# A change to a kernel

A Trainium2 kernel in Tile. Each change is traced through the code before it is run; then its result is given, and at the end why.

## The inputs

From the reference program:

~~~python
D_MODEL = 1024
BATCH = 1
SEQ = 1024
DEPTH = 2
GRID_W = 64
CTX_LEN = 256
N_ATT_HEADS = 4
ATT_HEAD_DIM = 64
ATT_V_DIM = 2 * ATT_HEAD_DIM
QK_WIDTH = N_ATT_HEADS * 2 * ATT_HEAD_DIM
ATT_WIDTH = N_ATT_HEADS * ATT_V_DIM
CONV_WIDTH = D_MODEL // 4
CONV_WIDTH_K = 3
FOURIER_WIDTH = D_MODEL // 4
FOURIER_GROUPS = 4
FOURIER_GROUP_DIM = FOURIER_WIDTH // FOURIER_GROUPS
MIX_WIDTH = ATT_WIDTH + CONV_WIDTH + FOURIER_WIDTH
IN_WIDTH = 2 * QK_WIDTH + ATT_WIDTH + 3 * CONV_WIDTH + FOURIER_WIDTH
SPLITS = (QK_WIDTH, 2 * QK_WIDTH, 2 * QK_WIDTH + ATT_WIDTH,
          2 * QK_WIDTH + ATT_WIDTH + CONV_WIDTH,
          2 * QK_WIDTH + ATT_WIDTH + 2 * CONV_WIDTH,
          2 * QK_WIDTH + ATT_WIDTH + 3 * CONV_WIDTH)
D_FF = 4 * D_MODEL
Q_BLOCK = 128
ROPE_BASE = 10000.0
LN_EPS = 1e-5
RMS_EPS = 1e-5
DEEPNORM_ALPHA = (2 * DEPTH) ** 0.25
DEEPNORM_BETA = (8 * DEPTH) ** -0.25
kernel_name = "hymba_diffattn_conv_fnet_deepnorm_trunk"
def setup_inputs(seed: int = 0) -> dict:
    key = jax.random.key(seed)
    ks = jax.random.split(key, 20)
    f32 = jnp.float32
    D = D_MODEL
    x = jax.random.normal(ks[0], (BATCH, SEQ, D), f32)
    c = jax.random.normal(ks[1], (BATCH, D), f32)
    ctx = jax.random.normal(ks[2], (BATCH, CTX_LEN, D), f32)
    c_ctx = jax.random.normal(ks[3], (D,), f32)
    w_mod = jax.random.normal(ks[4], (DEPTH, D, 6 * D), f32) * D ** -0.5
    b_mod = jax.random.normal(ks[5], (DEPTH, 6 * D), f32) * 0.02
    col_scale = jnp.ones((IN_WIDTH,), f32).at[2 * QK_WIDTH:2 * QK_WIDTH + ATT_WIDTH].set(DEEPNORM_BETA)
    w_in = jax.random.normal(ks[6], (DEPTH, D, IN_WIDTH), f32) * D ** -0.5 * col_scale
    diff_lambda = jax.random.normal(ks[7], (DEPTH, 4, ATT_HEAD_DIM), f32) * 0.1
    subln_w = 1.0 + 0.02 * jax.random.normal(ks[8], (DEPTH, ATT_V_DIM), f32)
    conv_w = jax.random.normal(ks[9], (DEPTH, CONV_WIDTH_K, CONV_WIDTH), f32) * CONV_WIDTH_K ** -0.5
    conv_b = jax.random.normal(ks[10], (DEPTH, CONV_WIDTH), f32) * 0.02
    w_out = jax.random.normal(ks[11], (DEPTH, MIX_WIDTH, D), f32) * MIX_WIDTH ** -0.5 * DEEPNORM_BETA
    ln1_g = 1.0 + 0.02 * jax.random.normal(ks[12], (DEPTH, D), f32)
    ln1_b = 0.02 * jax.random.normal(ks[13], (DEPTH, D), f32)
    w_up = jax.random.normal(ks[14], (DEPTH, D, D_FF), f32) * D ** -0.5 * DEEPNORM_BETA
    w_down = jax.random.normal(ks[15], (DEPTH, D_FF, D), f32) * D_FF ** -0.5 * DEEPNORM_BETA
    ln2_g = 1.0 + 0.02 * jax.random.normal(ks[16], (DEPTH, D), f32)
    ln2_b = 0.02 * jax.random.normal(ks[17], (DEPTH, D), f32)
    return {"x": x, "c": c, "ctx": ctx, "c_ctx": c_ctx, "w_mod": w_mod, "b_mod": b_mod,
            "w_in": w_in, "diff_lambda": diff_lambda, "subln_w": subln_w, "conv_w": conv_w,
            "conv_b": conv_b, "w_out": w_out, "ln1_g": ln1_g, "ln1_b": ln1_b, "w_up": w_up,
            "w_down": w_down, "ln2_g": ln2_g, "ln2_b": ln2_b}
def setup_inputs(seed=0):
    import zlib
    import numpy as np
    out = dict(_drawn_inputs(seed))
    spreads = {}
    factors = {'b_mod': 2.808, 'diff_lambda': 3.539, 'subln_w': 8.0, 'conv_b': 8.0}
    for name, (base, spread) in spreads.items():
        noise = np.random.default_rng([zlib.crc32(name.encode()), seed]).standard_normal(out[name].shape)
        drawn = base * np.exp(spread * noise) if base else spread * noise
        out[name] = __import__('jax').numpy.asarray(drawn.astype(out[name].dtype))
    for name, factor in factors.items():
        out[name] = (out[name] * factor).astype(out[name].dtype)
    return out
~~~

## The kernel

This version passes the check below. Parts that the changes do not touch are left out, as marked.

~~~python
import math
import numpy as np
import concourse.bacc as bacc
import concourse.bass as bass
import concourse.tile as tile
from concourse import mybir
from concourse.bass_utils import run_bass_kernel_spmd
F32 = mybir.dt.float32
F32R = mybir.dt.float32r
AF = mybir.ActivationFunctionType
ALU = mybir.AluOpType
AX = mybir.AxisListType
PSUM = bass.MemoryType.PSUM
DRAM = bass.MemoryType.DRAM
D = 1024
SEQ = 1024
CTX = 256
TOK = SEQ + CTX
DEPTH = 2
NH = 4
FF = 4096
KT = D // 128
NFF = FF // 128
ALPHA = (2 * DEPTH) ** 0.25
SCALE = 64 ** -0.5
LN_EPS = 1e-5
# ... lines 27 to 48 left out
FL = 2
# ... lines 50 to 69 left out
NPL = 2
# ... lines 71 to 77 left out
    wm = a["w_mod"]
# ... lines 79 to 102 left out
    half = 32
# ... lines 104 to 133 left out
class Prog:
# ... lines 135 to 141 left out
        self.wsrc, self.wrdy, self.wraw = [], [], []
# ... lines 143 to 151 left out
    def s5(self, dt=F32, shape=(128, 1280)):
        return self.sp.tile(list(shape), dt, tag="s5", bufs=self.N5, name=self.nm("a"))
    def s4(self, dt=F32, shape=(128, 1024)):
        return self.s4p.tile(list(shape), dt, tag="s4", bufs=self.N4, name=self.nm("b"))
    def t5(self, dt=F32, shape=(128, 1280)):
        return self.s4p.tile(list(shape), dt, tag="t5", bufs=12, name=self.nm("t"))
    def mw(self):
        return self.s4p.tile([128, 2, 256], F32, tag="mw", bufs=2, name=self.nm("w"))
# ... lines 160 to 173 left out
    def sm(self, shape, dt=F32, bufs=4, tag=None):
        tag = tag or "sm" + "x".join(map(str, shape))
        return self.cp.tile(list(shape), dt, tag=tag, bufs=bufs, name=self.nm("c"))
    def cst(self, shape, dt=F32):
        n = self.nm("k")
        return self.cp.tile(list(shape), dt, tag=n, bufs=1, name=n)
    def p3(self):
        t = self.pp.tile([128, 3, 512], F32, tag="p3", bufs=2, name=self.nm("p"))
        return t.rearrange("p a b -> p (a b)")
    def p2(self):
        return self.pp.tile([128, 2, 512], F32, tag="p2", bufs=4, name=self.nm("q"))
    def p1(self):
        return self.pp.tile([128, 512], F32, tag="p1", bufs=self.NP1, name=self.nm("q"))
    def dr(self, shape, dt=F32):
        n = self.nm("d")
        return self.dp.tile(list(shape), dt, tag=n, bufs=1, name=n)
    def load(self, dst, src):
        if dst.dtype == F32R:
            dst = dst.bitcast(F32)
        self.last_load = self.nc.sync.dma_start(dst, src).ins
# ... lines 194 to 197 left out
    def lo(self, out, x, hi, eng=None):
        (eng or self.nc.vector).tensor_tensor(out, x, hi, op=ALU.subtract)
    def mm3(self, out, lh, ll, rh, rl, start, stop, on=False):
        mm = self.nc.tensor.matmul
        mm(out, lh, rh, start=start, stop=False, skip_group_check=on)
        mm(out, lh, rl, start=False, stop=False, skip_group_check=on)
        mm(out, ll, rh, start=False, stop=stop, skip_group_check=on)
# ... lines 205 to 231 left out
        self.mhalf = self.cst([128, 10])
        nc.vector.memset(self.mhalf, -0.5)
        self.sT = self.cst([128, KT, 2])
        nc.scalar.activation(self.sT, c, AF.Exp, scale=-1.0)
# ... lines 236 to 244 left out
        self.grow = {}
# ... lines 246 to 261 left out
        sm = self.cst([128, 2, 2])
        nc.vector.reduce_sum(sm, pr, axis=AX.X)
# ... lines 264 to 275 left out
        acc = {}
        def job(q, kt):
            cs = slice(256 * q, 256 * q + 256)
            def load():
                w = self.mw()
                with self.tc.issue_after(self.anchor):
                    self.load(w, self.a["wmr"][idx, :, kt:kt + 2, cs])
                return w
# ... lines 284 to 307 left out
        for load, run in self.mod_jobs(idx):
# ... lines 309 to 318 left out
        for i, (_, run) in enumerate(jobs):
# ... lines 320 to 327 left out
        ps = self.tailp()
# ... lines 329 to 349 left out
    def fold(self, l, which, lc, ch, vecs):
        nc = self.nc
        A = self.sm([128, 2, KT], bufs=4, tag="fold")
# ... lines 353 to 358 left out
    def first_xmod(self):
        nc = self.nc
        X, raw, wm, pm, rs = [], {}, {}, {}, {}
# ... lines 362 to 414 left out
        PS = [[(s0, a[:, 0:512]), (s1, a[:, 512:1024])],
# ... lines 416 to 418 left out
        W = []
# ... lines 420 to 454 left out
        raw = self.s4(F32, shape)
        self.load(raw, src)
        hi = self.s4(F32R, shape)
        lo = (los or self.s4)(F32R, shape)
# ... lines 459 to 461 left out
    def pre(self, X, groups, per, ahead=0):
        ws = [self.wget() for _ in range(2)]
        self.wq_fill(ahead)
        ps = [None, None]
# ... lines 466 to 480 left out
        wh, wl = self.wrdy.pop(0)
        ps = self.p3()
# ... lines 483 to 508 left out
        hi, lo = self.hl_out.pop(0)
# ... lines 510 to 515 left out
        hi, lo = self.s5(F32R), self.s5(F32R)
# ... lines 517 to 521 left out
    def vproj(self, X, l, pair):
# ... lines 523 to 525 left out
        for t in range(TOK // 128):
            ps = self.p1()
            sl = slice(128 * t, 128 * t + 128)
            for kt in range(KT):
                xh, xl = X[kt]
                wh, wl = w[kt // 4]
# ... lines 532 to 567 left out
    def fourier1(self, f, n):
# ... lines 569 to 573 left out
        R = self.s5(F32, [128, 10, 128])
# ... lines 575 to 597 left out
        hi = self.s5(F32R, [128, 10, 128])
        lo = self.s5(F32R, [128, 10, 128])
# ... lines 600 to 629 left out
    def fourier2(self, b, n):
        nc = self.nc
        P = n // 256
# ... lines 633 to 638 left out
        hi, lo = self.comps[b]
# ... lines 640 to 651 left out
        def s2(k):
# ... lines 653 to 655 left out
            for i in range(2):
                r = 2 * k + i
                sl = slice(128 * r, 128 * r + 128)
# ... lines 659 to 700 left out
    def in_proj(self, X, l, PS=None):
        with self.tc.manual_schedule():
            self.in_steps(X, l, PS)
    def in_steps(self, X, l, PS):
# ... lines 705 to 720 left out
        def tail():
# ... lines 722 to 822 left out
        for _ in bg:
# ... lines 824 to 839 left out
    def head_load(self, h, l):
# ... lines 841 to 843 left out
        Q, K = [], []
# ... lines 845 to 856 left out
    def att_S(self, h, qb, keys, p):
        nc = self.nc
        Q, K = self.heads[h]
# ... lines 860 to 862 left out
        ps = self.p3()
# ... lines 864 to 870 left out
    def att_C(self, l, h, b, sums):
        nc = self.nc
        Q, K = self.heads[h]
        qs = slice(SEQ + 128 * b, SEQ + 128 * b + 128)
        ks = slice(SEQ, TOK)
        ps = self.p3()
# ... lines 877 to 883 left out
        S = [sums[:, 8 + b:9 + b], self.sm([128, 1], bufs=12)]
# ... lines 885 to 958 left out
        ps = self.p1()
# ... lines 960 to 973 left out
        for _ in range(Y2):
# ... lines 975 to 988 left out
        hi = self.s5(F32R)
        lo = self.s5(F32R)
        self.hl[h] = hi, lo
# ... lines 992 to 1001 left out
        hi, lo = self.hl[3]
# ... lines 1003 to 1017 left out
    def attention_steps(self, l):
# ... lines 1019 to 1023 left out
        st = {}
# ... lines 1025 to 1044 left out
        self.hl = {}
        O = self.out_proj_setup(l)
        v1(V1[0])
        for i in range(N + LAG + 1):
            T = []
            k = i - LAG
            if 0 <= k < N:
# ... lines 1052 to 1055 left out
                T = [self.att_T(E, Ec and Ec[0], st["aT", kh, kqb], kb, g) for g in range(3)]
# ... lines 1057 to 1062 left out
            if i < N:
# ... lines 1064 to 1068 left out
                S = [sums[:, qb + b:qb + b + 1], self.sm([128, 1], bufs=12)]
# ... lines 1070 to 1124 left out
            if 0 <= k < N:
# ... lines 1126 to 1128 left out
                elif kh and kqb == FQ[0] * 2:
                    tails.append(self.att_fin(l, kh - 1, *st["h", kh - 1]))
# ... lines 1131 to 1134 left out
        self.hl[3] = self.s5(F32R), self.s5(F32R)
        fin = self.att_last(l, *st["h", NH - 1])
        O.start2()
        for j, k in enumerate(FE[1:]):
            next(fin, None)
# ... lines 1140 to 1144 left out
        for _ in fin:
            pass
        self.mt_store(3, *self.hl[3], TOK if l == 0 else SEQ)
# ... lines 1148 to 1150 left out
        return O.finish()
    def stats(self, st):
        nc = self.nc
        mv = self.sm([128, 2], bufs=4, tag="mv")
# ... lines 1155 to 1163 stand in the diff
        self.load(t, ap.to_broadcast([128, D]))
        return t
    def to_T(self, ys, A, B, v, X, t0):
        nc = self.nc
        w = 128 * len(ys)
        keep = None
        for kp in range(KT // 2):
            if keep:
                self.nc.sync.dma_start(*keep)
            pt = self.p1()
            tmp = self.s4(F32, [128, 512])
            for k in range(2):
                kt = 2 * kp + k
                for i, y in enumerate(ys):
                    nc.tensor.transpose(pt[:, w * k + 128 * i:w * k + 128 * i + 128],
                                        y[:, 128 * kt:128 * kt + 128], self.ident)
            for k in range(2):
                kt = 2 * kp + k
                hi, lo = X[kt]
                sl = slice(t0, t0 + w)
                pk = pt[:, w * k:w * k + w]
                tk = tmp[:, w * k:w * k + w]
                nc.scalar.activation(hi[:, sl], pk, AF.Identity, bias=B[:, v, kt:kt + 1],
                                     scale=A[:, v, kt:kt + 1])
# ... lines 1188 to 1190 left out
                else:
                    nc.scalar.activation(tk, pk, AF.Identity, bias=B[:, v, kt:kt + 1],
                                         scale=A[:, v, kt:kt + 1])
# ... lines 1194 to 1200 left out
    def out_proj_setup(self, l):
        nc = self.nc
        n = TOK if l == 0 else SEQ
        T = n // 128
        W, ld, gs, X2, xr, ys, s6, P = {}, {}, {}, [], {}, {}, {}, {}
        st = {}
        self.yn = {}
        self.XF = self.dr([KT, 128, SEQ if l else TOK])
        def mload(t, parts):
            sl = slice(128 * t, 128 * t + 128)
# ... lines 1211 to 1215 left out
        def rload(t):
            if t < T:
                if t in (0, 9):
                    v = int(t > 8)
                    gs[v] = self.bcast(self.grow[(l, 2, v)], self.s5(F32, [128, D]))
                xr[t] = self.s4()
                self.load(xr[t], self.xres[t])
        def raff(t):
            if l and t < T:
                nc.gpsimd.tensor_tensor(xr[t], xr[t], st["lg"], op=ALU.mult)
                nc.gpsimd.tensor_tensor(xr[t], xr[t], st["lb"], op=ALU.add)
        def mms(t, c, kts):
# ... lines 1228 to 1233 left out
            sl = slice(128 * t, 128 * t + 128)
# ... lines 1235 to 1261 left out
        def evac(t, c):
            if c == 0:
                ys[t] = self.s4()
                s6[t] = self.sm([128, 2, 6], bufs=3)
            h = slice(c, c + 512)
            nc.vector.tensor_tensor(ys[t][:, h], P.pop((t, c)), gs[int(t >= 8)][:, h], op=ALU.mult)
# ... lines 1268 to 1291 left out
        def turn(t):
            work.append(self.to_T([ys.pop(t), ys.pop(t + 1)], *st["AB"], int(t >= 8), X2, 128 * t))
# ... lines 1294 to 1347 left out
        self.X2d = {t: self.dr([128, D]) for t in range(T)}
# ... lines 1349 to 1351 left out
            def load():
                if q not in G:
                    G[q] = [[self.ma() for _ in range(2)]
                            for _ in range(2)]
                    for i in range(2):
                        c = slice(512 * q + 256 * i, 512 * q + 256 * i + 256)
                        for j in range(2):
                            self.load(G[q][j][i], self.a["lnr"][l, j:j + 1, c].to_broadcast([128, 256]))
                w = self.mw()
                self.load(w.rearrange("p a b -> p (a b)"), self.yn[t][:, cs])
                return w
# ... lines 1363 to 1388 left out
    def mlp_blocks(self, X2, l):
        nc = self.nc
        T, HB = SEQ // 128, SEQ // 2
        NG = (NFF // 2 - NPL) // 2
        act, v, g = nc.scalar, nc.vector, nc.gpsimd
        self.gs, self.wraw = {}, []
# ... lines 1395 to 1398 left out
        def back(k=1):
# ... lines 1400 to 1413 left out
        def sum_add(k):
# ... lines 1415 to 1423 left out
        def sum_split(k):
# ... lines 1425 to 1431 left out
        def plain(f, tasks):
            wh, wl = self.wrdy.pop(0)
            ps = self.p3()
            h = 0
            for c in (0, 512):
                for k0 in (0, 4):
                    for kt in range(k0, k0 + 4):
                        xh, xl = X2[kt]
                        self.mm3(ps[:, c:c + 512], wh[:, kt], wl[:, kt], xh[:, c:c + 512], xl[:, c:c + 512],
                                 kt == 0, kt == KT - 1)
                    for q in tasks.get(h, ()):
                        q()
                    h += 1
            return plain_evac(f, ps)
        ready = self.ready
        st = [plain_evac(f, ready[f]) for f in range(2)]
# ... lines 1448 to 1452 left out
        P = lambda fn, *a: (lambda: fn(*a))
# ... lines 1454 to 1464 left out
        NP = NFF // 2
        R, F, U, W = {}, {}, {}, {}
        seq = [(NPL, 1), (NPL, 2), (NPL + 1, 1), (NPL + 1, 2)]
# ... lines 1468 to 1471 left out
        def wload(p):
            if p < NP:
                R[p] = [self.s4(F32, [128, KT, 128]) for _ in range(2)]
                for i in range(2):
                    self.load(R[p][i], self.a["wu"][l, 2 * p + i])
        def wsum(n):
# ... lines 1478 to 1494 left out
        def whi(n):
            if n < N:
                F[n] = [y[:, HB:SEQ].rearrange("p (k f) -> p k f", k=4) for y in X2[n % 4]]
                act.copy(F[n][0], W[n])
        def wlo(n):
            if n < N:
                self.lo(F[n][1], W.pop(n), F[n][0])
# ... lines 1502 to 1507 left out
        Q, H, todo = {}, {}, []
# ... lines 1509 to 1511 left out
        def evac(n):
            p, i = seq[n]
            a, b, c = Q[p]
            if i == 1:
                H[p] = [self.s5(F32, [128, 2, HB]) for _ in range(2)]
            q, r = H[p][:2]
            y = None
            if i in (1, 6):
                act.copy(q[:, int(i == 6)], a)
            elif i == 7:
                act.copy(r[:, 1], a)
                y = r[:, 1]
                return lambda: v.tensor_tensor(y, c, y, op=ALU.add), lambda: square(y)
            elif i == 2:
                y = q[:, 0]
                v.tensor_tensor(y, b, y, op=ALU.add)
            elif i == 4:
                act.activation(r[:, 0], a, AF.Relu)
                return None, lambda: act.activation(r[:, 0], r[:, 0], AF.Square)
            elif i == 3:
                y = q[:, 1]
                v.tensor_tensor(y, c, y, op=ALU.add)
                Q.pop(p)
            return None, None if y is None else (lambda: square(y))
# ... lines 1536 to 1559 left out
        down = self.down_blocks(l, NG)
# ... lines 1561 to 1588 left out
        for _ in bg:
# ... lines 1590 to 1593 left out
        for _ in down:
            pass
    def mlp_blocks0(self, X2, l):
        nc = self.nc
        n = TOK
        T, HB, Q2 = n // 128, n // 2, n // 4
        NG = (NFF // 2 - NPL) // 2
        act, v, g = nc.scalar, nc.vector, nc.gpsimd
        self.gs, self.wraw = {}, []
# ... lines 1603 to 1611 left out
        def tail():
# ... lines 1613 to 1617 left out
        def back(k=1):
# ... lines 1619 to 1632 left out
        def sum_add(k):
# ... lines 1634 to 1642 left out
        def sum_split(k):
# ... lines 1644 to 1649 left out
        WP = {}
# ... lines 1651 to 1654 left out
        def pconv(f):
# ... lines 1656 to 1658 left out
            act.copy(hi, raw)
            self.lo(lo, raw, hi)
            WP[f] = hi, lo
        def plain(f, tasks):
            wh, wl = WP.pop(f)
            ps = self.p3()
            h = 0
            for c, w in chunks(n):
                for k0 in (0, 4):
                    for kt in range(k0, k0 + 4):
                        xh, xl = X2[kt]
                        self.mm3(ps[:, c:c + w], wh[:, kt], wl[:, kt], xh[:, c:c + w], xl[:, c:c + w],
                                 kt == 0, kt == KT - 1)
                    for q in tasks.get(h, ()):
                        q()
                    h += 1
            return plain_evac(f, ps)
        B = {1: lambda k: [y[:, :HB] for y in X2[k]],
             2: lambda k: [y[:, :HB] for y in X2[k + 4]],
             3: lambda k: [y[:, HB:] for y in X2[k + 4]],
             5: lambda k: [y[:, :HB] for y in TS[k][0]],
             6: lambda k: [y[:, HB:] for y in TS[k][0]],
             7: lambda k: [y[:, :HB] for y in TS[k][1]],
# ... lines 1682 to 1691 stand in the diff
                R[p] = [self.s4(F32, [128, KT, 128]) for _ in range(2)]
                for i in range(2):
                    self.load(R[p][i], self.a["wu"][l, 2 * p + i])
        def wsum(n):
            if n >= N:
                return
            p, i = seq[n]
# ... lines 1699 to 1703 left out
            elif i == 6:
                v.tensor_tensor(U[p][:, 1], U[p][:, 0], a11, op=ALU.subtract)
            elif i == 7:
                v.tensor_tensor(a21, a11, a21, op=ALU.subtract)
            elif i == 3:
                v.tensor_tensor(a12, a12, U[p][:, 1], op=ALU.subtract)
# ... lines 1710 to 1716 stand in the diff
                self.lo(F[n][1], W.pop(n), F[n][0])
        def prod(n, o, start):
            hi, lo = F.pop(n)
            i = seq[n][1]
            for h in range(2):
                c = slice(Q2 * h, Q2 * h + Q2)
                for k in range(4):
                    xh, xl = B[i](k)
                    self.mm3(o[:, h, :Q2], hi[:, k], lo[:, k], xh[:, c], xl[:, c], start and k == 0, k == 3, not start)
        Q, H = {}, {}
# ... lines 1727 to 1730 left out
        def evac(n):
            p, i = seq[n]
            ps = Q[p][i][:, :, :Q2]
            h = H.setdefault(p, {})
            y = None
            if i == 1:
                h["q"] = self.t5(F32, [128, 2, HB])
            if i == 7:
                h["r"] = self.t5(F32, [128, 2, HB])
            if i in (1, 6):
                act.copy(two(h["q"][:, int(i == 6)]), ps)
            elif i == 7:
                y = h["r"][:, 1]
                act.copy(two(y), ps)
                c = Q[p][5][:, :, :Q2]
                return lambda: v.tensor_tensor(two(y), c, two(y), op=ALU.add), lambda: square(y)
            elif i == 2:
                y = h["q"][:, 0]
                v.tensor_tensor(two(y), ps, two(y), op=ALU.add)
            elif i == 4:
                y = h["r"][:, 0]
                act.activation(two(y), ps, AF.Relu)
                Q.pop(p)
                return None, lambda: act.activation(y, y, AF.Square)
            elif i == 3:
                y = h["q"][:, 1]
                v.tensor_tensor(two(y), ps, two(y), op=ALU.add)
            return None, None if y is None else (lambda: square(y))
        def hsums(p, k):
            h = H[p]
            q, r = h["q"], h["r"]
            if k == 0:
                h["s"], h["t"] = self.t5(F32, [128, 2, HB]), self.t5(F32, [128, 2, HB])
            s, t = h["s"], h["t"]
            o, x, y, op = ((s[:, 0], q[:, 1], r[:, 1], ALU.add), (t[:, 0], q[:, 0], q[:, 1], ALU.subtract),
                           (s[:, 1], s[:, 0], q[:, 0], ALU.subtract), (t[:, 1], r[:, 0], s[:, 1], ALU.subtract))[k]
            v.tensor_tensor(o, x, y, op=op)
        def hstore(p):
            h = H.pop(p)
            n = p - NPL
# ... lines 1771 to 1774 left out
        P = lambda fn, *a: (lambda: fn(*a))
        ready = self.ready
        praw(2)
        praw(3)
        st = [plain_evac(f, ready[f]) for f in range(2)]
        pconv(2)
        sum_load(0)
# ... lines 1782 to 1797 stand in the diff
            q = Q.setdefault(p, {})
            q[i] = q[{6: 1, 7: 1, 4: 1, 3: 5}[i]] if i in (6, 7, 4, 3) else self.p2()
            prod(k, q[i], i in (1, 2, 5))
            nxt = evac(k)
            whi(k + 3)
# ... lines 1803 to 1808 stand in the diff
            post = nxt[1]
            if k == 0:
                st[3]()
            if p > NPL and i in (5, 6):
                hsums(p - 1, 0 if i == 5 else 2)
# ... lines 1814 to 1827 stand in the diff
            while tails or self.tailq:
                tail()
# ... lines 1830 to 1836 stand in the diff
        self.sbuf(20)
        for _ in down:
            pass
    def down_blocks(self, l, NG):
        nc = self.nc
        n = SEQ if l else TOK
        T, HB, NB = n // 128, n // 2, D // 2
        act, v, g = nc.scalar, nc.vector, nc.gpsimd
        TH = T // 2
# ... lines 1846 to 1850 left out
        seq = [(n, i) for n in range(NG) for i in order]
        prods = [(n, i, t) for n in range(NG) for i, t in steps]
        acc = [None] * T
        RW, RH, FW, FH, TT = {}, {}, {}, {}, {}
        def wload(n, j, m):
            if n < NG:
                f = 2 * NPL + 4 * n
                RW[n, j, m] = (self.s4 if n or l else self.s5)(F32, [128, 2, NB])
                self.load(RW[n, j, m], self.a["wd"][l, f:f + 4].rearrange("(e j) p d -> j p e d", j=2)
                          [j][:, :, NB * m:NB * m + NB])
# ... lines 1861 to 1863 left out
        def form(n, i):
            w = lambda j, m: RW[n, j, m]
            if i == 5:
                TT[n, 1] = self.s5(F32, [128, 2, NB])
                (g if n else v).tensor_tensor(TT[n, 1], w(0, 1), w(0, 0), op=ALU.subtract)
                x = TT[n, 1]
            elif i == 6:
                TT[n, 2] = self.s5(F32, [128, 2, NB])
                g.tensor_tensor(TT[n, 2], w(1, 1), TT[n, 1], op=ALU.subtract)
                x = TT[n, 2]
            elif i == 7:
                g.tensor_tensor(w(0, 1), w(1, 1), w(0, 1), op=ALU.subtract)
                x = w(0, 1)
            elif i == 4:
                g.tensor_tensor(w(1, 0), w(1, 0), TT[n, 2], op=ALU.subtract)
# ... lines 1879 to 1882 left out
            FH[n, i] = hh, hl = self.s5(F32R, [128, 2, HB]), self.s5(F32R, [128, 2, HB])
            act.copy(hh, h)
            yield
            FW[n, i] = wh, wl = self.s5(F32R, [128, 2, NB]), self.s5(F32R, [128, 2, NB])
# ... lines 1887 to 1893 stand in the diff
            c = slice(128 * t, 128 * t + 128)
            for e in range(2):
                self.mm3(ps, hh[:, e, c], hl[:, e, c], wh[:, e], wl[:, e], start and e == 0, e == 1, not start)
        to = {1: (0, 0), 5: (1, 1), 6: (0, 1), 3: (0, 1), 7: (1, 1), 2: (0, 0), 4: (1, 0)}
# ... lines 1898 to 1908 left out
        for n in range(NG):
            for x in loads:
                flat.append((lambda n=n, x=x: wload(n, *x[2:])) if x[0] == "w" else (lambda n=n, x=x: hload(n, x[1])))
# ... lines 1912 to 1925 left out
        f = form(*seq[0])
        next(f)
        yield
        next(f)
        for _ in f:
            pass
        yield
# ... lines 1933 to 1938 stand in the diff
        xr = {}
        self.acc = acc
        gate = lambda t: self.gs[int(t >= 8)][:, :D]
        def rload(t):
            if t < T:
                xr[t] = self.s5()
                self.load(xr[t][:, :D], self.X2d[t])
        def fold(t):
            if t < T:
                y = acc[t]
# ... lines 1949 to 1973 stand in the diff
            HR.append(raw[:, :n])
        def hconv():
            raw = HR.pop(0)
            hi, lo = self.s5(F32R), self.s5(F32R)
            act.copy(hi[:, :n], raw)
            self.lo(lo[:, :n], raw, hi[:, :n], g)
            H.append((hi, lo))
        def hl(f):
            hraw(f)
            hconv()
        def gload(v=0):
            self.gs[v] = self.bcast(self.grow[(l, 5, v)], self.s5()[:, :D])
        n = SEQ if l else TOK
        N = len(prods)
        P = lambda fn, *a: (lambda: fn(*a))
        if l:
            tail = [[gload], [P(wl, 0)], [P(wl, 1), wm], [P(wl, 2), wm], [P(wl, 3), wm],
                    [wm, P(rload, 0), P(rload, 1)], [P(hl, 0), P(hl, 1)], [P(fold, 0), P(hl, 2), P(fold, 1)],
# ... lines 1992 to 1999 stand in the diff
            while len(evq) > k or any(e[1] is bank for e in evq):
                a, ps, first = evq.pop(0)
                if first:
                    act.copy(a, ps)
# ... lines 2004 to 2009 stand in the diff
                    pass
                j = k // TH + 2
                fm = iter(())
                if j < len(seq):
                    loads_to(11 * seq[j][0] + need[seq[j][1]] + 4)
# ... lines 2015 to 2027 stand in the diff
            if k == 7 and l:
                self.later()
        evac(0)
        if l:
            self.lastW = W
# ... lines 2033 to 2054 stand in the diff
    def wload(self):
        if self.wsrc:
            src, shape, _ = self.wsrc.pop(0)
            raw = self.s4(F32, shape)
            self.load(raw, src)
            self.wraw.append(raw)
    def wconv(self, eng=None, late=False):
        if self.wraw:
            raw = self.wraw.pop(0)
            hi, lo = self.s4(F32R, raw.shape), self.s4(F32R, raw.shape)
            self.nc.scalar.copy(hi, raw)
            self.wlo = lambda: self.lo(lo, raw, hi, eng)
            if not late:
                self.wlo()
            self.wrdy.append((hi, lo))
    def finish_last(self, l, H, lo, banks, pre):
        nc = self.nc
        T = SEQ // 128
        lg = self.bcast(self.a["lnr"][l, 2:3])
        lb = self.bcast(self.a["lnr"][l, 3:4])
        W = self.lastW
        P = {}
        halves = (slice(0, 512), slice(512, 1024))
        def mm(t, c, r):
            sl = slice(128 * t, 128 * t + 128)
            if (t, c) not in P:
                P[t, c] = banks[(2 * t + c // 512) % 8]
            for i in r:
# ... lines 2083 to 2092 stand in the diff
        def fin2(t):
            nc.vector.tensor_tensor(o[t], o[t], lb, op=ALU.add)
            self.store(self.out[128 * t:128 * t + 128], o.pop(t))
        st, o = {}, {}
        for t in range(T):
            pre(t)
            y = self.acc[t]
            s6 = self.sm([128, 2, 6], bufs=3)
# ... lines 2101 to 2104 left out
            for k, c in enumerate((0, 512)):
                mm(t, c, range(3, 4) if t == 0 else range(4))
                nc.vector.tensor_tensor(y[:, c:c + 512], P.pop((t, c)), y[:, c:c + 512], op=ALU.add)
                nc.vector.bn_stats(s6[:, k], y[:, c:c + 512])
                if k == 0 and t:
                    fin1(t - 1)
                if k == 0 and t > 1:
# ... lines 2112 to 2126 stand in the diff
    def finish(self, l):
        with self.tc.manual_schedule():
            return self.finish_steps(l)
    def finish_steps(self, l):
# ... lines 2131 to 2182 stand in the diff
            for i, kt in enumerate(kts):
                for j in range(nt):
                    nc.tensor.transpose(pt[:, w * i + 128 * j:w * i + 128 * j + 128],
                                        self.acc[t0 + j][:, 128 * kt:128 * kt + 128], self.ident)
            v = int(t0 >= 8)
            sl = slice(128 * t0, 128 * t0 + w)
            for i, kt in reversed(list(enumerate(kts))):
                hi, lo = X[kt]
                pk = pt[:, w * i:w * i + w]
                s, b = A[:, v, kt:kt + 1], B[:, v, kt:kt + 1]
                if kt % 2:
                    nc.vector.tensor_scalar(tmp[:, i], pk, s, b, op0=ALU.mult, op1=ALU.add)
                else:
                    nc.scalar.activation(tmp[:, i], pk, AF.Identity, bias=b, scale=s)
                    nc.scalar.activation(hi[:, sl], pk, AF.Identity, bias=b, scale=s)
                    self.lo(lo[:, sl], tmp[:, i], hi[:, sl], nc.gpsimd)
            for i, kt in enumerate(kts):
                if kt % 2:
                    hi, lo = X[kt]
                    nc.scalar.copy(hi[:, sl], tmp[:, i])
                    self.lo(lo[:, sl], tmp[:, i], hi[:, sl], nc.gpsimd)
        def part(i, kt, c, w):
            wh, wl = F[i]
# ... lines 2206 to 2230 stand in the diff
        for kt in range(FO, KT):
            seq += [(1, kt - FO), (0, kt)]
        seq += [(1, kt) for kt in range(KT - FO, KT)]
        for kt in range(KT):
            for i, k in seq[2 * kt:2 * kt + 2]:
                part(i, k, 0, 512)
            if kt >= FT:
                turn(4, 4, (kt - FT,), self.p1())
        for kt in range(KT):
            if kt < FT:
                turn(4, 4, (KT - FT + kt,), self.p1())
            for i in range(2):
                part(i, kt, 512, 512)
            if kt % 2 == 1:
                turn(8, 2, (kt - 1, kt), self.p1())
            if kt == 0:
                self.wload()
        self.wconv()
# ... lines 2249 to 2251 left out
        self.ready = [[(slice(0, SEQ), p[:, :SEQ])] for p in ps]
        return X
def build(nc, a, out, upto=99):
    Prog.N5 = 25
    with tile.TileContext(nc, schedule_with_timeline_sim=True) as tc:
        with tc.tile_pool(name="cp", bufs=1) as cp, tc.tile_pool(name="sp", bufs=1) as sp, \
             tc.tile_pool(name="dp", bufs=1, space=DRAM) as dp:
            P = Prog(nc, tc, a, out, (cp, sp, dp))
            with tc.manual_schedule():
                P.setup()
                X, PS = P.first_xmod()
            P.xres = {t: a["xn"][128 * t:128 * t + 128] for t in range(10)}
            step = 0
            for l in range(DEPTH):
                for f in (lambda: P.in_proj(X, l, P.ready if l else PS), lambda: P.attention(l), lambda: None,
# ... lines 2267 to 2270 left out
                    if step % 5 == 1:
                        X2 = r
                    if step % 5 == 4:
                        X = r
# ... lines 2275 to 2287 left out
~~~

## The check

Each version is built for the chip and then run in the instruction-level simulator with its race detector on. The run must end, and the outputs must be finite and agree with the reference within bounds. A version can fail by a data race, a semaphore race, a deadlock, NaN or inf, wrong values, a read of memory that it has not written, or a refusal by the build. The simulator fills memory that was never written with NaN and refuses most reads of bytes that still belong to an earlier tile. Tile gives a tile its slot at its first write; tiles of one tag take their slots in the order in which the code first writes them, while other ready work may be reordered; a deadlock over slots is found when the kernel is built.

## Change 1, to the kernel above

~~~diff
--- before.py
+++ after.py
@@ -1155,9 +1155,10 @@
         nc.vector.bn_aggr(mv, st)
         r = self.sm([128, 1], bufs=12)
         nc.vector.tensor_scalar(r, mv[:, 1:2], LN_EPS, None, op0=ALU.add)
+        m = self.sm([128, 1], bufs=12)
+        nc.vector.tensor_scalar(m, mv[:, 0:1], -1.0, None, op0=ALU.mult)
         nc.gpsimd.tensor_tensor(r, r, self.mhalf[:, 0:1], op=ALU.pow)
-        m = self.sm([128, 1], bufs=12)
-        nc.vector.scalar_tensor_tensor(m, mv[:, 0:1], -1.0, r, op0=ALU.mult, op1=ALU.mult)
+        nc.gpsimd.tensor_tensor(m, m, r, op=ALU.mult)
         return r, m, mv[:, 0:1]
     def bcast(self, ap, t=None):
         t = self.s4() if t is None else t
@@ -1682,10 +1683,11 @@
              4: lambda k: [y[:, HB:] for y in TS[k][1]]}
         NP = NFF // 2
         R, F, U, W = {}, {}, {}, {}
-        seq = [(NPL, 1), (NPL, 2)]
-        for p in range(NPL, NP):
-            seq += [(p, 5), (p, 6)] + [(p, 2)] * (p > NPL) + [(p, 7), (p, 3)]
-            seq += [(p + 1, 1)] * (p < NP - 1) + [(p, 4)]
+        a, b = NPL, NPL + 1
+        seq = [(a, 1), (a, 2), (b, 1), (a, 5), (a, 6), (b, 2), (a, 7), (a, 3), (a, 4)]
+        seq += [(b, 5), (b, 6), (b + 1, 1), (b, 7), (b, 3), (b, 4)]
+        for p in range(b + 1, NP):
+            seq += [(p, 5), (p, 6), (p, 2), (p, 7)] + [(p + 1, 1)] * (p < NP - 1) + [(p, 3), (p, 4)]
         N = len(seq)
         def wload(p):
             if p < NP:
@@ -1710,7 +1712,12 @@
             W[n] = {1: a11, 2: a12, 3: a12, 4: a22, 7: a21}[i] if i not in (5, 6) else U[p][:, i - 5]
         def whi(n):
             if n < N:
-                F[n] = [y[:, HB:HB + 512].rearrange("p (k f) -> p k f", k=4) for y in X2[n % 4]]
+                if n < 2:
+                    y = self.t5(F32R)
+                    y = y[:, :512], y[:, 512:1024]
+                else:
+                    y = [y[:, HB:HB + 512] for y in X2[n % 4]]
+                F[n] = [x.rearrange("p (k f) -> p k f", k=4) for x in y]
                 act.copy(F[n][0], W[n])
         def wlo(n):
             if n < N:
@@ -1782,16 +1789,13 @@
         st.append(plain(2, {0: [P(sum_add, 0), P(pconv, 3)], 1: [st[0], P(sum_load, 1), P(sum_split, 0)],
                             2: [st[1], P(wload, NPL), P(sum_add, 1)], 3: [P(sum_split, 1), P(sum_load, 2), back],
                             4: [P(sum_add, 2), back], 5: [P(sum_split, 2), P(sum_load, 3)]}))
-        st.append(plain(3, {0: [P(sum_add, 3)], 1: [P(sum_split, 3), st[2], P(wload, NPL + 1)], 2: [back], 3: [back],
-                            4: [back], 5: [back]}))
+        st.append(plain(3, {0: [P(sum_add, 3)], 1: [P(sum_split, 3), P(wload, NPL + 1), P(wsum, 0), P(wsum, 1)], 2: [lambda: st[2](), back], 3: [back],
+                            4: [P(whi, 0), P(wlo, 0)], 5: [P(whi, 1), P(wlo, 1)]}))
         self.psum(0)
         self.tailp = lambda: self.p2().rearrange("p a b -> p (a b)")
-        for n_ in range(4):
+        for n_ in range(2, 4):
             wsum(n_)
-        for n_ in range(3):
-            whi(n_)
-        for n_ in range(2):
-            wlo(n_)
+        whi(2)
         down = self.down_blocks(l, NG)
         post = None
         for k, (p, i) in enumerate(seq):
@@ -1803,6 +1807,8 @@
             wlo(k + 2)
             if nxt[0]:
                 nxt[0]()
+            if i == 3:
+                wload(p + 2)
             wsum(k + 4)
             if post:
                 post()
@@ -1814,14 +1820,12 @@
                 hsums(p - 1, 1 if i == 5 else 3)
             if i == 6 and p > NPL:
                 hstore(p - 1)
-            if i == 3:
-                wload(p + 2)
             if i == 7:
                 tail()
             if i == 4:
                 tail()
             back(BKU[i])
-            if p == NP - 1 and i in (2, 7, 3):
+            if p == NP - 1 and i in (6, 2, 7, 3, 4):
                 next(down)
         post()
         for _ in bg:
@@ -1830,7 +1834,6 @@
         self.flush_bg()
         while tails:
             tail()
-        next(down)
         for k in range(4):
             hsums(NP - 1, k)
         hstore(NP - 1)
@@ -1887,7 +1890,7 @@
             act.copy(wh, x)
             self.lo(hl, h, hh)
             yield
-            self.lo(wl, x, wh, g)
+            self.lo(wl, x, wh, g if n or l else v)
         def prod(n, i, t, ps, start):
             hh, hl = FH[n, i]
             wh, wl = FW[n, i]
@@ -1933,6 +1936,8 @@
         loads_to(7 if l else 6)
         for _ in form(*seq[1]):
             pass
+        if l == 0:
+            yield
         self.psum(8)
         bk = {"x": [self.p1() for _ in al], "y": [self.p1() for _ in range(8 - TH)]}
         W, H, S, HR = [], [], [], []
@@ -1949,25 +1954,24 @@
                 g.tensor_tensor(y, y, gate(t), op=ALU.mult)
                 v.scalar_tensor_tensor(y, xr.pop(t)[:, :D], ALPHA, y, op0=ALU.mult, op1=ALU.add)
                 rload(t + 2)
-        def fold_late(t):
-            if t < T:
-                g.tensor_tensor(acc[t], acc[t], gate(t), op=ALU.mult)
-            if t >= FL:
-                y = acc[t - FL]
-                v.scalar_tensor_tensor(y, xr.pop(t - FL)[:, :D], ALPHA, y, op0=ALU.mult, op1=ALU.add)
-                rload(t - FL + 2)
         def wl(f):
             raw = self.s5()
             self.load(raw[:, :D], self.a["wd"][l, f])
             S.append(raw[:, :D])
-        def wm(scale=True):
+        def wm():
             raw = S.pop(0)
-            if scale:
-                g.tensor_tensor(raw, raw, gate(0), op=ALU.mult)
+            g.tensor_tensor(raw, raw, gate(0), op=ALU.mult)
             hi, lo = self.s4(F32R), self.s4(F32R)
             act.copy(hi, raw)
             self.lo(lo, raw, hi)
             W.append((hi, lo))
+        def whi():
+            hi, lo = self.s4(F32R), self.s4(F32R)
+            act.copy(hi, S[0])
+            W.append((hi, lo))
+        def wlo():
+            hi, lo = W[-1]
+            self.lo(lo, S.pop(0), hi)
         def hraw(f):
             raw = self.s5()
             self.load(raw[:, :n], self.HL[f])
@@ -1992,8 +1996,9 @@
                     [P(hl, 3), P(fold, 2), P(fold, 3)]]
             tail = {N - 4 * (9 - a) + b: f for a, fs in enumerate(tail) for b, f in enumerate(fs)}
         else:
-            tail = {-16: P(wl, 0), -13: P(wl, 1), -12: P(wm, False), -10: P(hraw, 0), -9: P(wm, False), -8: P(hraw, 1),
-                    -7: hconv, -6: gload, -5: hconv, -4: P(gload, 1), -3: P(rload, 0), -2: P(rload, 1)}
+            tail = {-20: P(wl, 0), -18: P(wl, 1), -16: whi, -15: wlo, -14: P(wl, 2), -13: whi, -12: wlo,
+                    -11: P(hraw, 0), -10: whi, -9: wlo, -8: hconv, -7: P(hraw, 1), -6: P(wl, 3), -5: hconv,
+                    -4: P(hraw, 2), -3: P(hraw, 3), -2: hconv, -1: whi}
             tail = {N + k: f for k, f in tail.items()}
         evq = []
         def evac(k, bank=None):
@@ -2004,6 +2009,7 @@
                 else:
                     v.tensor_tensor(a, ps, a, op=ALU.add)
         fm = iter(())
+        lag = 2 if l else 1
         for k, (n_, i, t) in enumerate(prods):
             if k % TH == 0:
                 for _ in fm:
@@ -2015,13 +2021,13 @@
                     fm = form(*seq[j])
             b, w = where(i, t)
             ps = bk[b][w]
-            evac(2, ps)
+            evac(lag, ps)
             prod(n_, i, t, ps, i in (1, 5, 2))
             r, c = to[i]
             if acc[t + TH * r] is None:
                 acc[t + TH * r] = self.s4()
             evq.append((acc[t + TH * r][:, NB * c:NB * c + NB], ps, n_ == 0 and first.get(i) == (r, c)))
-            evac(2)
+            evac(lag)
             next(fm, None)
             if k in tail:
                 tail[k]()
@@ -2033,22 +2039,13 @@
             self.finish_last(l, H, lambda: None, bk["x"] + bk["y"], lambda t: fold(t + 4))
             yield
             return
-        tasks = {0: [P(hraw, 2), P(wl, 2)], 1: [P(wl, 3)], 2: [hconv, P(hraw, 3)], 3: [wm], 4: [hconv], 5: [wm],
-                 T - 1: [P(fold_late, T + i) for i in range(FL)]}
-        for t in range(T):
-            c = slice(128 * t, 128 * t + 128)
-            for m in range(2):
-                ps = (bk["x"] + bk["y"])[(2 * t + m) % 8]
-                evac(2, ps)
-                d = slice(NB * m, NB * m + NB)
-                for e in range(2):
-                    self.mm3(ps, H[e][0][:, c], H[e][1][:, c], W[e][0][:, d], W[e][1][:, d], e == 0, e == 1)
-                evq.append((acc[t][:, d], ps, False))
-            evac(0)
-            fold_late(t)
-            for f in tasks.get(t, ()):
-                f()
-        self.lastW, self.lastH = W[2:], H[2:]
+        wlo()
+        gload(0)
+        hconv()
+        rload(0)
+        rload(1)
+        gload(1)
+        self.lastW, self.lastH, self.xr = W, H, xr
         self.psum(2)
         self.tailp = self.p1
         yield
@@ -2083,10 +2080,8 @@
                 self.mm3(P[t, c], H[i][0][:, sl], H[i][1][:, sl], W[i][0][:, c:c + 512], W[i][1][:, c:c + 512],
                          i == 0, i == 3)
         def fin1(t):
-            r, mv = st.pop(t)
-            m = self.sm([128, 1], bufs=12)
+            r, m, _ = st.pop(t)
             y = self.acc[t]
-            nc.vector.scalar_tensor_tensor(m, mv[:, 0:1], -1.0, r, op0=ALU.mult, op1=ALU.mult)
             nc.scalar.activation(y, y, AF.Identity, bias=m, scale=r)
             o[t] = self.s4()
             nc.gpsimd.tensor_tensor(o[t], y, lg, op=ALU.mult)
@@ -2112,15 +2107,10 @@
                     fin2(t - 2)
             if t == T - 1:
                 fin2(t - 1)
-            mv = self.sm([128, 2], bufs=4, tag="mv")
-            nc.vector.bn_aggr(mv, s6)
-            r = self.sm([128, 1], bufs=12)
-            nc.vector.tensor_scalar(r, mv[:, 1:2], LN_EPS, None, op0=ALU.add)
-            nc.gpsimd.tensor_tensor(r, r, self.mhalf[:, 0:1], op=ALU.pow)
-            st[t] = r, mv
+            st[t] = r, _, mean = self.stats(s6)
         x = self.s4()
         for c in halves:
-            nc.vector.scalar_tensor_tensor(y[:, c], y[:, c], mv[:, 0:1], lg[:, c], op0=ALU.subtract, op1=ALU.mult)
+            nc.vector.scalar_tensor_tensor(y[:, c], y[:, c], mean, lg[:, c], op0=ALU.subtract, op1=ALU.mult)
         for c in halves:
             nc.vector.scalar_tensor_tensor(x[:, c], y[:, c], r, lb[:, c], op0=ALU.mult, op1=ALU.add)
             self.store(self.out[128 * t:128 * t + 128, c], x[:, c])
@@ -2131,52 +2121,52 @@
         nc = self.nc
         T = TOK // 128
         A, B = self.fold(l + 1, 2, l, 0, (0, 1))
-        W = {0: self.lastW, 1: []}
+        W, H = self.lastW, self.lastH
         X, F = [], []
-        st, raws = {}, []
+        s6, st = {}, {}
         self.xres = {}
         self.wraw = []
-        def wraw(f):
-            raw = self.s4()
-            self.load(raw, self.a["wd"][l, f])
-            raws.append(raw)
-        def wmul(i):
-            nc.gpsimd.tensor_tensor(raws[i], raws[i], self.gs[1], op=ALU.mult)
-        def wconv():
-            raw = raws.pop(0)
-            hi, lo = self.s5(F32R, [128, D]), self.s5(F32R, [128, D])
-            nc.scalar.copy(hi, raw)
-            self.lo(lo, raw, hi, nc.gpsimd)
-            W[1].append((hi, lo))
-        def fin(t):
-            r, mv = st.pop(t)
-            m = self.sm([128, 1], bufs=12)
+        xr = self.xr
+        def rload(t):
+            if t < T:
+                xr[t] = self.s4()
+                self.load(xr[t], self.X2d[t])
+        def half(t, c):
+            ps = self.p1()
+            sl = slice(128 * t, 128 * t + 128)
+            for i in range(4):
+                self.mm3(ps, H[i][0][:, sl], H[i][1][:, sl], W[i][0][:, c:c + 512], W[i][1][:, c:c + 512],
+                         i == 0, i == 3)
+            y = self.acc[t][:, c:c + 512]
+            nc.vector.tensor_tensor(y, ps, y, op=ALU.add)
+        def gate(t):
             y = self.acc[t]
-            nc.vector.scalar_tensor_tensor(m, mv[:, 0:1], -1.0, r, op0=ALU.mult, op1=ALU.mult)
+            nc.gpsimd.tensor_tensor(y, y, self.gs[int(t >= 8)], op=ALU.mult)
+        def resid(t):
+            y = self.acc[t]
+            nc.vector.scalar_tensor_tensor(y, xr.pop(t)[:, :D], ALPHA, y, op0=ALU.mult, op1=ALU.add)
+        def norm(t):
+            y = self.acc[t]
+            s6 = self.sm([128, 2, 6], bufs=3)
+            for k, c in enumerate((0, 512)):
+                nc.vector.bn_stats(s6[:, k], y[:, c:c + 512])
+            r, m, _ = self.stats(s6)
             nc.scalar.activation(y, y, AF.Identity, bias=m, scale=r)
             if t < 8:
                 self.xres[t] = self.dr([128, D])
                 self.store(self.xres[t], y)
         def down(t):
-            sl = slice(128 * t, 128 * t + 128)
-            y = self.acc[t]
-            s6 = self.sm([128, 2, 6], bufs=3)
-            for k, c in enumerate((0, 512)):
-                ps = self.p1()
-                for i in range(2):
-                    hh, hl = self.lastH[i]
-                    wh, wl = W[int(t >= 8)][i]
-                    self.mm3(ps, hh[:, sl], hl[:, sl], wh[:, c:c + 512], wl[:, c:c + 512], i == 0, i == 1)
-                nc.vector.tensor_tensor(y[:, c:c + 512], ps, y[:, c:c + 512], op=ALU.add)
-                nc.vector.bn_stats(s6[:, k], y[:, c:c + 512])
-                if k == 0 and t:
-                    fin(t - 1)
-            mv = self.sm([128, 2], bufs=4, tag="mv")
-            nc.vector.bn_aggr(mv, s6)
-            r = self.sm([128, 1], bufs=12)
-            nc.vector.tensor_scalar(r, mv[:, 1:2], LN_EPS, None, op0=ALU.add)
-            nc.gpsimd.tensor_tensor(r, r, self.mhalf[:, 0:1], op=ALU.pow)
-            st[t] = r, mv
+            if t < T:
+                half(t, 0)
+            if t:
+                resid(t - 1)
+            if t < T:
+                half(t, 512)
+            if t:
+                norm(t - 1)
+            if t < T:
+                gate(t)
+                rload(t + 2)
         def turn(t0, nt, kts, pt):
             w = 128 * nt
             tmp = self.s4(F32, [128, len(kts), w])
@@ -2206,25 +2196,18 @@
             self.mm3(ps[i][:, c:c + w], wh[:, kt], wl[:, kt], X[kt][0][:, c:c + w], X[kt][1][:, c:c + w],
                      kt == 0, kt == KT - 1)
         self.in_push(l + 1)
-        wraw(2)
-        wraw(3)
         for t in range(T):
             down(t)
-            if t < 2:
-                wmul(t)
+            if 5 <= t <= 8:
+                X += [(self.s5(F32R), self.s5(F32R)) for _ in range(2)]
+                turn(0, 4, (2 * t - 10, 2 * t - 9), self.p3())
+            if t == 6:
                 self.wload()
-            if t in (2, 3):
-                wconv()
-            if t == 4:
+            if t == 8:
                 self.wconv(nc.gpsimd)
-            if t == 4:
-                X += [(self.s5(F32R), self.s5(F32R)) for _ in range(KT)]
-            if 5 <= t <= 8:
-                turn(0, 4, (2 * t - 10, 2 * t - 9), self.p3())
-            if t == 8:
-                self.wconv(nc.vector, True)
-        self.wlo()
-        fin(T - 1)
+                self.wload()
+        self.wconv(nc.gpsimd)
+        down(T)
         F += [self.wrdy.pop(0), self.wrdy.pop(0)]
         ps = [self.p3(), self.p3()]
         seq = [(0, kt) for kt in range(FO)]
~~~

### Trace

1. Inventory, in diff order.
 - `stats`: `m` is computed in two steps (DVE, then Pool in place), tag sm128x1.
 - `seq` in `mlp_blocks0` is reordered.
 - `whi(0)` and `whi(1)` go to `t5` tiles. `wsum`/`whi`/`wlo` for n=0,1 move into `plain(3)`, and `st[2]` moves to h=2.
 - `wload(p + 2)` moves ahead of `wsum(k + 4)`.
 - `next(down)` runs at (6, 2, 7, 3, 4), and the later call is dropped; `down_blocks` gains a yield for l == 0.
 - In `form`, the low-part subtraction of the weights moves to DVE for l == 0 and n == 0.
 - The l == 0 `tail` map now prepares all four W and H pairs; the `for t in range(T)` product loop is gone, and `lag` is 1.
 - `finish_last` uses `stats`.
 - `finish_steps` does all four products, gate, residual and norm, with `xr` in `s4` and X taken in `s5` two pairs at a time.

2. `stats`. DVE writes `m` as -mean, Pool writes `r`, then Pool computes `m*r`. Are the operands legal? All are SBUF [128,1] tiles, Pool touches no PSUM, and each Q7 core reads only its own partitions. The old value was -mean*r as well. `mean` in `finish_last` is `mv[:, 0:1]`, the third return value. The name `_` is assigned in that scope and nothing visible reads it. This closes.

3. `seq`, with a=2, b=3: a1, a2, b1, a5, a6, b2, a7, a3, a4 are indices 0 to 8, and b5, b6, c1, b7, b3, b4 are 9 to 14. Is R[c] loaded when `wsum(11)` (c1) runs? That is step 7 (a3), where `wload(p + 2)` loads c, and the new position puts it before `wsum(k + 4)`. A middle trip: d1 is index 19, its `wsum` is at step 15, and d was loaded at step 13. Both hold.

4. Does an in-place sum overwrite `a12` before product 2's split has read it? `wsum(n)` for i=3 runs at step n-4, and `wlo(m)` for i=2 runs at step m-2, earlier in its step. The gap n-m must be at least 2. It is 6 for a, 8 for b, 3 for a middle p and 2 for the last p. The last case shares a step, where `wlo(k + 2)` comes first.

5. PSUM tag p2, four slots. a1, a2, b1, a5 fill them. b2 at index 5 needs a slot: a2 was read by `evac(1)` and is free. The tail after a7 finds b2 drained. a1 stays for a7 and a4, a5 for a3. In a middle trip, c1, c5, the tail's tile and d1 make four. This holds with slots drawn from the free ones.

6. `h` tiles in `t5`. Live at most: q_a, q_b, r_a, s_a, t_a at index 9. The old order peaked at the same five. The two new F tiles die at prod(0) and prod(1), where of the `h` tiles at most q_a is beside them. The `t5` use of the hidden sum code is not printed. F[n] for n ≥ 2 stays in `X2[n % 4][:, HB:]`, written after `plain(3)` in code. `lambda: st[2](), back` parses as two list items.

7. `next(down)`: five calls instead of four, with one more yield before `self.psum(8)`. The number of yields in lines 1912 to 1925 is not shown. The shift by one on both sides is consistent, and `form(*seq[1])` then comes after the last prod.

8. Tail map. W: `whi` at -16, -13, -10, -1, each closed by a `wlo`, the last after the loop: four pairs. H: `hconv` at -8, -5, -2 and after the loop, against `hraw` 0 to 3: four pairs. `S` and `HR` empty in order. The values are consistent: (acc + H·W)·gate + ALPHA·x equals the old sum.

9. SBUF slots on entry to `finish_steps`. `acc[t + TH * r] = self.s4()` gives 10 tiles of tag s4 for T = 10. `whi` in `down_blocks` takes `self.s4(F32R), self.s4(F32R)` four times: 8 tiles, all read by `half(t, c)` for i in range(4) up to t = 9. So 18 s4 slots are held through down(9). In the old code W[0] held 4, and `W[1]` sat in s5.

10. How many s4 slots can there be? `Prog.N5 = 25` fixes s5 at 25 × 5120 = 128000 B per partition. `self.sbuf(20)` runs before this stage; its body is not printed. The Trainium skill's SBUF page gives 224 KiB less 16 KiB of descriptor scratch, about 208 KiB or 212992 B. By that figure the remainder is about 85000 B, or 20 whole slots of 4096 B, before `cp` and `mw`. With the argument 20, s4 likely has 20 slots. Is s5 really that large here? The old finish held `lastH` (4), `W[1]` (4) and X (16), that is 24 at once, so it cannot be much smaller.

11. s5 in the new code: H 8, X up to 16, `gs` 2. At t = 8 `gs[0]` is dead after gate(7), so 8 + 16 + 1 = 25. It just fits.

12. s4 by trips. xr[0] and xr[1] are s5 tiles. down(0): `rload(2)` is number 19. down(1): `rload(3)` is number 20. down(2): `rload(4)` finds none; it waits for xr[2], whose last read is `resid(2)` in down(3). Does that close a cycle? The waiter is a load on the sync queue, and `resid(2)` on DVE needs only xr[2], loaded earlier. Merely a stall.

13. t = 5. down(5) runs `resid(4)`, `norm(4)`, `gate(5)`, `rload(7)`. Held: 10 acc, 8 W, xr[5] and xr[6]; xr[7] waits for xr[5]. Then `turn(0, 4, (0, 1), self.p3())` makes `tmp = self.s4(...)`. The reversed loop begins with kt = 1, so its first write is `nc.vector.tensor_scalar(tmp[:, i], ...)` on DVE. Which release can serve it? xr[5] ends at `resid(5)` in down(6), a DVE instruction later in code. acc[0..3] are read by the turns up to t = 8, and acc[4..9] and W are needed later. `finish` wraps all this in `self.tc.manual_schedule()`, and the DVE queue is strict FIFO, so the later `resid(5)` cannot pass the waiting `tensor_scalar`. The wait never ends.

14. Would slightly more slots help? With 21, xr[5], xr[6], xr[7] fill them and tmp still waits on `resid(5)`. With 22, t = 5 passes, but at t = 7 the `wload` raw from t = 6 plus xr[7], xr[8], xr[9] fill all, and tmp waits on `resid(7)` of down(8). 23 are needed: 25 × 5120 + 23 × 4096 = 222208 B, above the page's figure of about 208 KiB.

15. Remaining places: X pairs are extended before the turn that indexes kt; `down(10)` only runs resid(9) and norm(9); `F` gets two converted pairs from two wloads. No other fault is visible.

16. Weighing. The products, sums and values agree, and the p2 and t5 changes appear to fit. The s4 demand in `finish_steps` exceeds what fits beside 25 s5 slots, and the waiter precedes its releaser on the same engine. The forecast is a slot deadlock found at build, the remaining doubt being the unprinted body of `sbuf`.

Verdict before the run: it deadlocks (chance of passing: 15 in 100).

### Result

The version deadlocked.

~~~text
DeadlockException: Deadlock detected!
Tile b_1872_13158 (needed by I-13159, InstDMACopy from kernel.py::193) is waiting for a slot of tag 's4' of pool 'sq_1507' (bufs=20); all of that tag's slots are held by b_1521_10559, b_1524_10569, b_1527_10581, b_1528_10590, b_1529_10598, b_1531_10608, b_1535_10621, b_1538_10633, b_1543_10670, b_1546_10682, b_1797_12717, b_1798_12718, b_1804_12753, b_1805_12754, b_1807_12780, b_1808_12781, b_1819_12867, b_1820_12868, b_1856_13066, b_1864_13112.
Tile q_1894_13248 (needed by I-13249, InstMatmult from kernel.py::202) is waiting for a slot of tag 'p1' of pool 'pp_1827' (bufs=2); all of that tag's slots are held by q_1879_13180, q_1880_13195.
If the tiles on a line above must be live at the same time, raise bufs= for their tag or give some of them another tag.
  line 2268, in kernel: build(nc, a, out)
  line 2239, in build: with tile.TileContext(nc, schedule_with_timeline_sim=True) as tc:
~~~

## Trying a fix

Step 13 found this: `b_1872` is xr[7], loaded in down(5); the 20 held s4 slots are ten acc, eight W, xr[5] (`b_1856`) and xr[6] (`b_1864`). The p1 pair `q_1879`, `q_1880` belongs to down(6), stuck behind the first write of `tmp`.

~~~diff
--- before.py
+++ after.py
@@ -2130,6 +2130,6 @@
         def rload(t):
             if t < T:
-                xr[t] = self.s4()
-                self.load(xr[t], self.X2d[t])
+                xr[t] = self.s5()
+                self.load(xr[t][:, :D], self.X2d[t])
         def half(t, c):
             ps = self.p1()
@@ -2199,10 +2199,10 @@
         for t in range(T):
             down(t)
-            if 5 <= t <= 8:
+            if 6 <= t <= 9:
                 X += [(self.s5(F32R), self.s5(F32R)) for _ in range(2)]
-                turn(0, 4, (2 * t - 10, 2 * t - 9), self.p3())
+                turn(0, 4, (2 * t - 12, 2 * t - 11), self.p3())
             if t == 6:
                 self.wload()
-            if t == 8:
+            if t == 9:
                 self.wconv(nc.gpsimd)
                 self.wload()
~~~

With xr in s5, s4 holds 18 tiles plus `tmp` and one raw weight, exactly 20, until down(9) releases W. The s5 count is 17, 21 and 23 at the turns of t = 6, 7 and 8; at t = 9 the eight H tiles are free before the last X pairs. Conversion at t = 9 uses W's slots. The risk is an unprinted s5 or s4 holder, or a fault in the next layer that this deadlock hid. Chance of passing: 77 in 100.

The patched version passed the check.

The run confirms that the four edits together pass the check; none was tested alone, and the patched version was not run on a chip. The `s5` count at the turn of t = 7 is 20, not 21: `gate(7)` in down(7) is the last read of `gs[0]`, which leaves eight H, eight X, three `xr` and `gs[1]`. The patch cures the fault for the check: `xr` leaves `s4`, and `rload(t + 2)` stays. It gives up the turn after down(5) and starts the first conversion and second raw load a trip later. Moving all turns and conversions behind down(9) might serve too, untried.

## Why change 1 failed

By the check's text, slots of one tag go out in first-write order. A write that waits for a slot cannot be served by a release standing later on its own engine, where that engine's order is fixed. That `manual_schedule` fixes it in code order is read from the code, and the `p1` line of the message agrees: the two tiles of down(6) wait for DVE reads behind the write of `tmp`.

The earlier kernel also had `tmp` in `s4`, but it kept four `W` tiles there, the other four in `s5`, and no `xr`.

On a chip. The build stops while the instructions are being ordered, so no program exists and nothing reaches a chip.

The trace in hindsight. Step 13 decided it, on the holders counted in step 9.

Step 13 has one false link: "Which release can serve it? xr[5] ends at `resid(5)`". xr[7] is first written before `tmp`, so xr[5]'s slot goes to xr[7]; `tmp` needs one release more, `resid(6)` in down(7), later still on DVE. The cycle stands.

Step 9 says too much with "18 s4 slots are held through down(9)". In the change, the last reads of acc[0..3] are the turn after down(8), so only the other 14 are sure to be held through down(9). The 18 held at t = 5 are right.

Step 10 rested on the unprinted body of `sbuf`; `bufs=20` settles the number of `s4` slots, though not the byte sum. Step 14's 21 and 22 slots recount correctly but were not run. The deadlock said nothing of the values in steps 2 to 8; the patched version, which leaves those parts as the change wrote them, passes.

To carry over. When a change keeps more tiles of one tag alive across a manually scheduled stage, count the holders at each new first write against the tag's slots. Give the releases first to the tiles of that tag whose first writes come earlier. Then check whether the release that is left for the waiting write stands later on the same engine's queue, or on another engine behind something that needs that write.
